# A change to a kernel

A Trainium2 kernel in Tile. Each change is traced through the code before it is run; then its result is given, and at the end why.

## The inputs

From the reference program:

~~~python
D_MODEL = 1024
BATCH = 1
SEQ = 256
DEPTH = 2
PLE_DIM = 256
D_FF = 2752
M_HEADS = 4
M_HEAD_DIM = 256
M_WIDTH = M_HEADS * M_HEAD_DIM
M_CHUNK = 64
CONV_K = 4
A_Q_HEADS = 16
A_KV_HEADS = 4
A_HEAD_DIM = 64
A_GROUP = A_Q_HEADS // A_KV_HEADS
A_WIDTH = A_Q_HEADS * A_HEAD_DIM
A_KV_WIDTH = A_KV_HEADS * A_HEAD_DIM
WINDOW = 128
A_BLOCK = 128
EPS = 1e-6
N_IN = 4 * M_WIDTH + 2 * M_HEADS + A_WIDTH + 2 * A_KV_WIDTH + 2 * D_MODEL
kernel_name = "hybrid_mlstm_swa_macaron_ple"
_drawn_inputs = setup_inputs
def setup_inputs(seed: int = 0) -> dict:
    key = jax.random.key(seed)
    ks = jax.random.split(key, 32)
    def w(k, fan_in, fan_out, scale=1.0):
        return jax.random.normal(k, (DEPTH, fan_in, fan_out), jnp.float32) * (scale * fan_in ** -0.5)
    def gain(k, n):
        return 1.0 + 0.05 * jax.random.normal(k, (DEPTH, n), jnp.float32)
    f_bias = jnp.linspace(3.0, 6.0, M_HEADS, dtype=jnp.float32)[None, :] + 0.1 * jax.random.normal(ks[10], (DEPTH, M_HEADS), jnp.float32)
    return {
        "x": jax.random.normal(ks[0], (BATCH, SEQ, D_MODEL), jnp.float32),
        "p": jax.random.normal(ks[1], (DEPTH, BATCH, SEQ, PLE_DIM), jnp.float32),
        "ffn1_norm": gain(ks[2], D_MODEL),
        "ffn1_w_gate": w(ks[3], D_MODEL, D_FF),
        "ffn1_w_up": w(ks[4], D_MODEL, D_FF),
        "ffn1_w_down": w(ks[5], D_FF, D_MODEL, 0.5),
        "mix_norm": gain(ks[6], D_MODEL),
        "w_in": w(ks[7], D_MODEL, N_IN),
        "m_conv_w": jax.random.normal(ks[8], (DEPTH, CONV_K, 2 * M_WIDTH), jnp.float32) * (CONV_K ** -0.5),
        "m_conv_b": 0.02 * jax.random.normal(ks[9], (DEPTH, 2 * M_WIDTH), jnp.float32),
        "m_igate_b": 0.1 * jax.random.normal(ks[11], (DEPTH, M_HEADS), jnp.float32),
        "m_fgate_b": f_bias,
        "m_out_norm": gain(ks[12], M_WIDTH),
        "a_q_norm": gain(ks[13], A_HEAD_DIM),
        "a_k_norm": gain(ks[14], A_HEAD_DIM),
        "a_sinks": 0.5 * jax.random.normal(ks[15], (DEPTH, A_Q_HEADS), jnp.float32),
        "w_branch_m": w(ks[16], M_WIDTH, D_MODEL),
        "w_branch_a": w(ks[17], A_WIDTH, D_MODEL),
        "w_out": w(ks[18], D_MODEL, D_MODEL, 0.5),
        "ffn2_norm": gain(ks[19], D_MODEL),
        "ffn2_w_gate": w(ks[20], D_MODEL, D_FF),
        "ffn2_w_up": w(ks[21], D_MODEL, D_FF),
        "ffn2_w_down": w(ks[22], D_FF, D_MODEL, 0.5),
        "ple_norm": gain(ks[23], D_MODEL),
        "ple_gate_w": w(ks[24], D_MODEL, D_MODEL),
        "ple_proj_w": w(ks[25], PLE_DIM, D_MODEL, 0.5),
    }
def setup_inputs(seed=0):
    import zlib
    import numpy as np
    out = dict(_drawn_inputs(seed))
    spreads = {}
    factors = {'ffn1_norm': 3.786,
     'mix_norm': 3.174,
     'm_conv_b': 46.192,
     'm_igate_b': 200.0,
     'm_out_norm': 5.676,
     'a_q_norm': 8.0,
     'a_k_norm': 8.0,
     'a_sinks': 56.852,
     'ffn2_norm': 4.157,
     'ple_norm': 37.663}
    for name, (base, spread) in spreads.items():
        noise = np.random.default_rng([zlib.crc32(name.encode()), seed]).standard_normal(out[name].shape)
        drawn = base * np.exp(spread * noise) if base else spread * noise
        out[name] = __import__('jax').numpy.asarray(drawn.astype(out[name].dtype))
    for name, factor in factors.items():
        out[name] = (out[name] * factor).astype(out[name].dtype)
    return out
~~~

## The kernel

This version passes the check below. Parts that the changes do not touch are left out, as marked.

~~~python
# ... lines 1 to 5 stand in the diff
from concourse.engine_type import EngineType
from concourse.masks import make_identity
from concourse._compat import with_exitstack
F32 = mybir.dt.float32
F32R = mybir.dt.float32r
BF16 = mybir.dt.bfloat16
AF = mybir.ActivationFunctionType
# ... lines 13 to 15 left out
P = 128
D = 1024
T = 256
NT = T // P
KT = D // P
DEPTH = 2
F = 2752
NB = 512
# ... lines 24 to 26 left out
AQ, AKV, AG, AD = 16, 4, 4, 64
EPS = 1e-6
NEG = -1e30
# ... lines 30 to 45 stand in the diff
        self.wp = pool("w", RING)
        self.slots = pool("slots", 22)
        self.gp = pool("g", 1)
        self.sc = pool("sc", 5)
        self.small = pool("small", 6)
# ... lines 51 to 73 stand in the diff
        self.advance(chain)
# ... lines 75 to 98 stand in the diff
        nc.vector.memset(self.mhalf, -0.5)
        self.h = [c.tile([P, D], F32, name=f"h{t}") for t in range(NT)]
        self.ones = c.tile([MH, P], F32, name="ones")
        nc.vector.memset(self.ones, 1.0)
        def mask(out, base, step, channel):
            nc.gpsimd.memset(out, 0.0)
            nc.gpsimd.affine_select(out=out, in_=out, compare_op=ALU.is_ge, fill=NEG, base=base,
# ... lines 106 to 111 left out
    def load(self, parts, *copies):
        self.pending.append((parts, copies))
        return parts
    def columns(self, src, p=None):
        _, k, n = src.shape
        run = QU // n
        view = lambda raw: raw[:, : k * n].rearrange("p (k n) -> p k n", k=k)
        return self.load([Part(i * n, min(run, k - i), n) for i in range(0, k, run)], (view, src))
    def unit(self, w, c0, n=NB):
        src = w[:, c0 : c0 + n].rearrange("(k p) n -> p k n", p=P)
        k = min(KT, HU // n)
        return sum((self.columns(src[:, i : i + k, :]) for i in range(0, KT, k)), [])
# ... lines 124 to 157 stand in the diff
        mm(ps, xh, wl, start=False, stop=False, **kw)
        mm(ps, xl, wh, start=False, stop=stop, **kw)
    def project(self, units, xT, base, use, apart=0):
        units = [[(sum(q.k for q in unit[:i]), part) for i, part in enumerate(unit)] for unit in units]
        todo = [(n, k0, part) for n, unit in enumerate(units) for k0, part in unit]
        cut = apart if apart > 0 else len(todo) + apart if apart < 0 else 0
        first, second = todo[:cut], todo[cut:]
        both = lambda items: [(x, t) for x in items for t in range(NT)]
        single = lambda items: [(x, t) for t in range(NT) for x in items]
        order = single(first) + both(second) if apart >= 0 else both(first) + single(second)
# ... lines 168 to 197 stand in the diff
                    mm(o, part.hi[:, k, cc], xT[0](kk), start=kk == 0 and c % 2 == 0, stop=False, **kw)
                    mm(o, part.hi[:, k, cc], xT[1](kk), start=False, stop=False, **kw)
                    mm(o, part.lo[:, k, cc], xT[0](kk), start=False, stop=kk == KT - 1, **kw)
                kk += 1
            self.drop(part)
        return ps
    def split(self, hi, lo, src):
        self.nc.scalar.copy(hi, src)
        self.nc.vector.tensor_tensor(lo, src, hi.bitcast(F32), op=ALU.subtract)
    def transposes(self, src, n):
        ps = self.bank("tp")
        for j in range(n):
            self.nc.tensor.transpose(ps[:, j * P : (j + 1) * P], src[:, j * P : (j + 1) * P], self.ident)
        return ps[:, : n * P].rearrange("p (j t) -> p j t", j=n)
    def to_T(self, src, xT, k0, t, n=4):
        ps = self.transposes(src, n)
# ... lines 214 to 224 stand in the diff
        return g
    def sumsq(self, t, n, ss):
        junk = self.scr("sq")
        self.nc.scalar.activation(junk, self.h[t][:, n * NB : (n + 1) * NB], AF.Square, scale=1.0 / 32.0,
# ... lines 229 to 246 stand in the diff
        nc, ssq, g = self.nc, {}, []
        def prepare():
            if following is not None:
                g.append(self.gain(following[0]))
                following[2]()
        def then(n, t, y):
            hv = self.h[t][:, n * NB : (n + 1) * NB]
            nc.vector.scalar_tensor_tensor(hv, y, scale, hv, op0=ALU.mult, op1=ALU.add)
            if following is None:
                nc.sync.dma_start(self.out[0, t * P : (t + 1) * P, n * NB : (n + 1) * NB], hv)
                return
            if n == 0:
# ... lines 259 to 265 stand in the diff
        prepare, then = sink
        nk = (F + P - 1) // P
        rest = F - (nk - 1) * P
        low = slice(0, rest)
        hT = self.new_T("hid", nk)
        units = [self.unit(wg, 0), self.unit(wu, 0)]
        def by_token():
            sg = {}
            def use(n, t, ps):
                if n == 0:
                    sg[t] = self.scr("sg")
# ... lines 277 to 289 stand in the diff
        def silu(ps, p=slice(0, P)):
            out = [self.scr("sg")[p, : x.shape[-1]] for x in ps]
            for o, x in zip(out, ps):
                nc.scalar.activation(o, x[p], AF.Silu)
            return out
        def by_feature(c0, n):
# ... lines 296 to 302 stand in the diff
                return lambda raw: raw[:, : KT * P].rearrange("p (k n) -> p k n", k=KT)[:, :, i * rest : (i + 1) * rest]
            unit = self.load([Part(0, KT, P)], *[(half(i), w[:, c0:].rearrange("(k p) n -> p k n", p=P))
# ... lines 305 to 311 stand in the diff
        last_features(F - rest)
        down = []
        for k0 in range(0, nk - 2, 2):
            down += self.columns(wd[k0 * P : (k0 + 2) * P, :].rearrange("(k p) n -> p k n", p=P))
        down += self.load([Part(0, 1, D), Part(D, 1, D, low)], (lambda raw: raw[:, :D], wd[(nk - 2) * P : (nk - 1) * P, :]),
                          (lambda raw: raw[low, D:], wd[(nk - 1) * P :, :]))
        def down_run():
            prepare()
# ... lines 320 to 346 stand in the diff
        prepare, then = sink
        pT = self.new_T("pT", 2)
        pp = []
        wp = self.columns(a["ple_proj_w"][l].rearrange("(k p) n -> p k n", p=P))
        wg = self.pair(a["ple_gate_w"][l], 0)
        def run():
            prepare()
            for t in range(NT):
                self.to_T(self.p[l][:, t, :], pT, 0, t, 2)
            ps = {(t, n): self.bank("pp") for t in range(NT) for n in range(2)}
            for k in range(2):
                for t in range(NT):
                    self.tick()
                    self.need(wp[k])
                    tok = slice(t * P, (t + 1) * P)
# ... lines 362 to 370 left out
            def use(n, t, ps):
                sg = self.scr("sg")
                nc.scalar.activation(sg, ps, AF.Sigmoid)
                nc.vector.tensor_tensor(sg, sg, pp[t][:, n * NB : (n + 1) * NB], op=ALU.mult)
                then(n, t, sg)
            self.project(wg, xT, "pg", use, apart=8)
        self.jobs.append(run)
    def mix(self, l, xT, sink):
        nc, a = self.nc, self.a
        w_in = a["w_in"][l]
        prepare, then = sink
        half = lambda n: slice(n * NB, (n + 1) * NB)
        att, rec = Swa(self, l), Mlstm(self, l, xT)
        ga, og, gm = [], rec.og, []
        groups = []
        def job(units, xT, base, use, before=None, **kw):
            def run():
                if before is not None:
                    before()
                self.project(units, xT, base, use, **kw)
            self.jobs.append(run)
        self.preludes[l] = lambda: (self.per_feature(l), rec.prepare(w_in), att.prepare())
        def before_q():
# ... lines 394 to 403 stand in the diff
        job(self.pair(w_in, C_V), xT, "v", rec.values)
        def gate(c0, out, gain=None, done=None):
            g = []
            def before():
                out.extend(self.slot("gate") for _ in range(NT))
                if gain is not None:
                    g.append(self.gain(gain))
            def use(n, t, ps):
                o = out[t][:, half(n)]
                nc.scalar.activation(o, ps, AF.Tanh, scale=0.5)
                if g:
                    nc.vector.scalar_tensor_tensor(o, o, 1.0, g[0][:, half(n)], op0=ALU.add, op1=ALU.mult)
                    done.add((t, n))
# ... lines 417 to 431 left out
        for hp in range(MH // 2):
            for part in range(2):
                rec.qk_job(w_in, part, hp)
# ... lines 435 to 438 left out
        mT = self.new_T("mT")
        def use_m(n, t, ps):
# ... lines 441 to 447 stand in the diff
        nc, a = self.nc, self.a
        nc_t = 2 * D // P
        rows = self.small.tile([P, P], F32, tag="rows", bufs=1, name=self.name("rows"))
# ... lines 451 to 453 left out
        for i, key in enumerate(("a_q_norm", "a_k_norm")):
# ... lines 455 to 460 left out
        ps = self.bank("tp")
# ... lines 462 to 466 left out
    def run(self, stages=None):
# ... lines 468 to 479 left out
        first = xT = self.new_T("uT")
# ... lines 481 to 483 left out
        for i, (_, block, scale, _) in enumerate(plan):
            following = None
            if i + 1 < len(plan):
                following = (plan[i + 1][0], self.new_T("uT"), lambda l=plan[i + 1][3]: self.preludes.get(l, int)())
            block(xT, self.sink(scale, following))
            xT = following and following[1]
        with self.tc.manual_schedule(engines={EngineType.PE, EngineType.Activation, EngineType.DVE}):
            self.prefetch()
            self.preludes.get(plan[0][3], int)()
            for l in range(DEPTH):
                self.p[l] = self.const.tile([P, NT, 2 * P], F32, name=f"p{l}")
                nc.sync.dma_start(self.p[l], a["p"][l, 0].rearrange("(t p) n -> p t n", p=P))
            ss = [self.col("ss", 2) for _ in range(NT)]
            for t in range(NT):
# ... lines 498 to 504 stand in the diff
                self.tick()
class Mlstm:
    def __init__(self, tr, l, xT):
# ... lines 508 to 514 stand in the diff
        nc.sync.dma_start(raw, w_in[:, C_IF : C_IF + 2 * MH].rearrange("(k p) n -> p k n", p=P))
        self.raw = raw
        self.bias = []
        for key in ("m_igate_b", "m_fgate_b"):
            b = tr.small.tile([MH, 1], F32, tag=key, bufs=2, name=tr.name(key))
            nc.sync.dma_start(b, tr.a[key][self.l][:, None])
            self.bias.append(b)
    def gate_weights(self):
        tr, nc = self.tr, self.nc
# ... lines 524 to 530 left out
        tr, nc = self.tr, self.nc
        w = self.wif
        ps = tr.bank("if")[:, :T]
# ... lines 534 to 538 left out
    def scans(self, ps):
        tr, nc = self.tr, self.nc
        G = [tr.scr("gates")[:MH].rearrange("h (r t) -> h r t", r=2) for _ in range(3)]
        I, LF, Fs, A, M, m = (G[r // 2][:, r % 2, :] for r in range(6))
        e, a0x = A, I[:, :P]
        nM = tr.small.tile([MH, T + P], F32, tag="nM", bufs=1, name=tr.name("nM"))
        nc.vector.tensor_scalar(I, ps[:MH], self.bias[0], None, op0=ALU.add)
        nc.scalar.copy(LF, ps[32 : 32 + MH])
        nc.vector.tensor_scalar(LF, LF, self.bias[1], None, op0=ALU.add)
# ... lines 548 to 554 stand in the diff
            nc.vector.tensor_tensor_scan(Fs[:, b], tr.ones, LF[:, b], 0.0, op0=ALU.mult, op1=ALU.add)
        nc.vector.tensor_tensor(A, I, Fs, op=ALU.subtract)
# ... lines 557 to 560 left out
        nc.vector.tensor_scalar(a0x, A[:, blk[0]], Fs[:, P - 1 : P], None, op0=ALU.add)
        nc.vector.tensor_scalar(nM[:, :T], M, -1.0, None, op0=ALU.mult)
# ... lines 563 to 569 stand in the diff
        self.cols = tr.small.tile([P, 5, MH], F32, tag="gcols", bufs=1, name=tr.name("gcols"))
        nc.vector.tensor_copy(self.cols, pc.rearrange("p (i h) -> p i h", i=5))
        self.em = tr.small.tile([P, NT, MH], F32, tag="em", bufs=1, name=tr.name("em"))
        nc.scalar.activation(self.em, self.cols[:, 3:5, :], AF.Exp, scale=-1.0)
    def values(self, n, t, ps):
        tr = self.tr
        if n == 0:
            for part in range(2):
                v = tr.slot("v", F32R).rearrange("p (h n) -> p h n", h=MH)
                self.nc.gpsimd.memset(v[:, :, MD : MD + 1].bitcast(F32), 1.0 - part)
                self.nc.gpsimd.memset(v[:, :, MD + 1 :].bitcast(F32), 0.0)
                self.v[t, part] = v
        s = (slice(None), slice(2 * n, 2 * n + 2), slice(0, MD))
        tr.split(self.v[t, 0][s], self.v[t, 1][s], ps.rearrange("p (h n) -> p h n", h=2))
    def qk_job(self, w_in, part, hp):
        c0 = part * D + hp * NB
        unit = self.tr.unit(w_in, c0)
        def run():
            for i, ps in enumerate(self.tr.project_T(unit, self.xT, "z")):
                self.tr.start(self.conv(ps, part, 2 * hp + i, c0 // P + 2 * i))
        self.tr.jobs.append(run)
    def conv(self, ps, part, hd, f):
        tr, nc = self.tr, self.nc
        ps = ps.rearrange("p (c t) -> p c t", c=2)
        acc = tr.scr("cv").rearrange("p (c t) -> p c t", c=2)
# ... lines 595 to 607 stand in the diff
        if part == 0:
            self.q[hd] = hl
        else:
            self.chains.append(tr.later(self.head(hd, self.q[hd], hl)))
    def decays(self):
        tr, nc = self.tr, self.nc
        N = T + P
        for hd in range(MH):
            ps = tr.bank("wt")[:, :N]
            nc.tensor.matmul(ps, tr.ident[:MH, hd : hd + 1].to_broadcast([MH, P]), self.nM, start=True, stop=False,
                             skip_group_check=True)
            for o in (slice(0, P), slice(T, N)):
                nc.tensor.matmul(ps[:, o], tr.identb, tr.mask_st, start=False, stop=True, skip_group_check=True)
            if hd % 2 == 0:
                two = tr.slot("w")[:, : 2 * N].rearrange("p (h t) -> p h t", h=2)
            w = two[:, hd % 2, :]
            for i in range(3):
# ... lines 625 to 634 stand in the diff
        first = True
        for s, tt, o in spans:
            ss = slice(s * P, (s + 1) * P)
            for c in range(2):
                for x, y in ((0, 0), (0, 1), (1, 0)):
                    nc.tensor.matmul(sp[:, o], k[x][:, c, ss], q[y][:, c, tt], start=first, stop=c == 1 and x == 1,
                                     skip_group_check=True)
                    first = False
        w = tr.scr("ws")[:, :N]
# ... lines 644 to 652 stand in the diff
            pairs = [(0, slice(0, P))] if t == 0 else [(0, slice(P, T)), (1, slice(T, N))]
            for i, (s, o) in enumerate(pairs):
                tr.mm3(num[t], pt[:, 0, o], pt[:, 1, o], v[s, 0][:, hd, :], v[s, 1][:, hd, :], i == 0,
                       i == len(pairs) - 1)
        den = {}
        for t in range(NT):
            den[t], r[t], ss[t] = tr.col("den"), tr.col("rd"), tr.col("sm")
            pd = num[t][:, MD : MD + 1]
            nc.vector.tensor_tensor(den[t], pd, self.em[:, t, hd : hd + 1], op=ALU.max)
            nc.vector.scalar_tensor_tensor(den[t], pd, -1.0, den[t], op0=ALU.mult, op1=ALU.max)
# ... lines 663 to 679 stand in the diff
    def __init__(self, tr, l):
# ... lines 681 to 687 stand in the diff
        nc.sync.dma_start(self.sink, a["a_sinks"][l][None, :].to_broadcast([P, AQ]))
    def begin(self):
        tr, nc = self.tr, self.nc
        for s in range(NT):
            v = tr.slot("vpad", F32R)[:, : 2 * NB].rearrange("p (x h d) -> p x h d", x=2, h=AKV)
            nc.gpsimd.memset(v.bitcast(F32), 0.0)
            for part in range(2):
                self.vpad[s, part] = v[:, part]
        self.kT = tr.slot("kT", F32R)[:, : 4 * T].rearrange("p (x b t) -> p x b t", x=2, b=2)
        self.nsink = tr.small.tile([P, AQ], F32, tag="nsink", bufs=2, name=tr.name("nsink"))
        nc.vector.tensor_scalar(self.nsink, self.sink, -1.0, None, op0=ALU.mult)
    def rms(self, ps, n):
        tr, nc = self.tr, self.nc
        sq, ss, r = tr.scr("sq")[:, : n * AD], tr.col("s8", 8)[:, :n], tr.col("r8", 8)[:, :n]
        nc.scalar.activation(sq, ps, AF.Square, scale=1.0 / 8.0)
        nc.vector.tensor_reduce(ss, sq.rearrange("p (h d) -> p h d", d=AD), axis=AX.X, op=ALU.add)
        nc.vector.tensor_scalar(ss, ss, EPS, None, op0=ALU.add)
        tr.power(r, ss)
        return r
    def put(self, hi, lo, src, gain):
        self.nc.scalar.mul(hi, src, gain)
        self.nc.vector.scalar_tensor_tensor(lo, src, gain, hi.bitcast(F32), op0=ALU.mult, op1=ALU.subtract)
    def keys(self, t, ps):
# ... lines 711 to 717 stand in the diff
        for g in range(2):
            v = ps[:, n:].rearrange("p (b g d) -> p b g d", g=2, d=AD)[:, :, g, :]
            o = [self.vpad[t, part].rearrange("p (b g) d -> p b g d", g=2)[:, :, g, g * AD : (g + 1) * AD]
# ... lines 721 to 732 stand in the diff
                qn.rearrange("p (j g d) -> p g j d", g=2, d=AD)[:, g],
# ... lines 734 to 750 stand in the diff
        rows = slice(g * AD, (g + 1) * AD)
        tok = slice(t * P, (t + 1) * P)
        hd = slice(4 * (2 * p + g), 4 * (2 * p + g) + 4)
        pr = tr.slot("pr")[:, : 4 * S].rearrange("p (j s) -> p j s", j=4)
        mx, den, es = tr.col("mx", 4), tr.col("dn", 4), tr.col("es", 4)
        def scores(j0):
            ps = tr.bank("sc").rearrange("p (j s) -> p j s", j=per)
            mask = tr.band[:, 2 * P - S :]
            nc.tensor.matmul(ps, tr.identb, mask[:, None, :].to_broadcast([P, per, S]), start=True, stop=False,
                             skip_group_check=True)
            for j in range(per):
                for x, y in ((0, 0), (0, 1), (1, 0)):
                    nc.tensor.matmul(ps[:, j, :], self.qT[x](4 * p + j0 + j, tok, p=rows), self.kT[rows, y, p, :S],
                                     start=False, stop=x == 1, skip_group_check=True)
            return ps
        def weights(j0, ps):
            js = slice(j0, j0 + per)
            nc.vector.tensor_reduce(mx[:, js], ps, axis=AX.X, op=ALU.max)
            nc.vector.scalar_tensor_tensor(mx[:, js], mx[:, js], -0.125, self.nsink[:, hd][:, js], op0=ALU.mult,
                                           op1=ALU.min)
            for j in range(per):
# ... lines 772 to 818 stand in the diff
_INS = ["x", "p", "ffn1_norm", "ffn1_w_gate", "ffn1_w_up", "ffn1_w_down", "mix_norm", "w_in", "m_conv_w", "m_conv_b",
        "m_igate_b", "m_fgate_b", "m_out_norm", "a_q_norm", "a_k_norm", "a_sinks", "w_branch_m", "w_branch_a",
        "w_out", "ffn2_norm", "ffn2_w_gate", "ffn2_w_up", "ffn2_w_down", "ple_norm", "ple_gate_w", "ple_proj_w"]
def kernel(**inputs):
    import numpy as np
    import concourse.bacc as bacc
    from concourse.bass_utils import run_bass_kernel_spmd
    nc = bacc.Bacc("TRN2", target_bir_lowering=False, num_devices=1)
    arrays, args = {}, {}
    for name in _INS:
        arr = np.ascontiguousarray(inputs[name])
        arrays[f"in_{name}_dram"] = arr
        args[name] = nc.dram_tensor(f"in_{name}_dram", arr.shape, mybir.dt.from_np(arr.dtype), kind="ExternalInput").ap()
# ... lines 832 to 836 left out
~~~

## The check

Each version is built for the chip and then run in the instruction-level simulator with its race detector on. The run must end, and the outputs must be finite and agree with the reference within bounds. A version can fail by a data race, a semaphore race, a deadlock, NaN or inf, wrong values, a read of memory that it has not written, or a refusal by the build. The simulator fills memory that was never written with NaN and refuses most reads of bytes that still belong to an earlier tile. Tile gives a tile its slot at its first write; tiles of one tag take their slots in the order in which the code first writes them, while other ready work may be reordered; a deadlock over slots is found when the kernel is built. The race detector takes semaphore waits and drains, with what follows from them, as order. Queue order serves between TensorE's matmuls and transposes, except in the row-tile case below; on another engine it does not order a compute instruction's write after an earlier compute instruction's read, whatever the distance. It also counts as data races, when nothing orders them, two engines on one PSUM bank and 32-partition quadrant, reads included; two matmuls from different row tiles of one tiling mode into one bank and quadrant; and two Pool instructions in which different Q7 cores both read or both write the same 16 partitions, the cores being counted from each operand's start partition. A wait on an engine's compute instruction covers its earlier compute instructions. Most reads of SBUF or PSUM bytes last written under another tensor's name are refused, padding included.

## Change 1, to the kernel above

~~~diff
--- before.py
+++ after.py
@@ -1,5 +1,6 @@
 from collections import deque
 from contextlib import ExitStack
+from math import prod
 import concourse.bass as bass
 import concourse.tile as tile
 from concourse import mybir
@@ -30,16 +31,85 @@
 RAW = 2
 RING = 8
 LATE = 4
+ACTIVE = 3
+AHEAD = 0.7
 VW = MD + 2
 SLOT = MH * VW
 C_V, C_O, C_IF, C_AQ, C_AKV, C_GM, C_GA = 2048, 3072, 4096, 4104, 5128, 5640, 6664
 class Part:
     def __init__(self, c0, k, n, p=slice(0, P)):
         self.c0, self.k, self.n, self.p = c0, k, n, p
-        self.hi = self.lo = None
+        self.hi = self.lo = self.ready = None
+class Clock:
+    COST = {"tensor": (0.0, 1 / 2400), "scalar": (0.06, 1 / 1120), "vector": (0.06, 1 / 960), "gpsimd": (1.0, 1 / 960)}
+    SYNC = 0.15
+    DMA = (2.0, 2.9)
+    def __init__(self):
+        self.t = dict.fromkeys(self.COST, 0.0)
+        self.stage, self.dma = None, 0.0
+    @property
+    def now(self):
+        return self.t["tensor"]
+    def begin(self, **ready):
+        outer = self.stage
+        self.stage = {**(outer or {}), **ready}
+        return outer
+    def end(self, outer):
+        done = self.done()
+        self.stage = outer
+        return done
+    def done(self):
+        return max((self.stage or {}).values(), default=self.now)
+    def charge(self, engine, n):
+        stage = self.stage or {}
+        others = [d for e, d in stage.items() if e != engine and (engine not in stage or e == "scalar")]
+        fixed, per = self.COST[engine]
+        start = max([self.t[engine], self.now] + others)
+        self.t[engine] = start + fixed + n * per
+        if self.stage is not None:
+            self.stage[engine] = self.t[engine] + self.SYNC
+    def wait(self, ready):
+        self.t["tensor"] = max(self.now, ready)
+    def load(self, ready):
+        latency, width = self.DMA
+        self.dma = max(self.dma, ready, self.now) + width
+        return self.dma + latency
+class Timed:
+    def __init__(self, clock, name, engine):
+        self.clock, self.name, self.engine = clock, name, engine
+    def __getattr__(self, op):
+        issue = getattr(self.engine, op)
+        def call(*args, **kw):
+            aps = [x for x in (*args, *kw.values()) if hasattr(x, "shape")]
+            size = lambda x: prod(x.shape[1:])
+            self.clock.charge(self.name, size(aps[0]) if self.name == "tensor" else max(map(size, aps)))
+            return issue(*args, **kw)
+        return call
+class Core:
+    def __init__(self, clock, nc):
+        for name in clock.COST:
+            setattr(self, name, Timed(clock, name, getattr(nc, name)))
+        self.sync = nc.sync
+class XT:
+    def __init__(self, tr, base, nk):
+        def part():
+            tiles = [tr.slot(base, F32R)[:, : 4 * T].rearrange("p (k t) -> p k t", k=4) for _ in range(0, nk, 4)]
+            return lambda k, tok=slice(0, T), n=None, p=slice(0, P): (
+                tiles[k // 4][p, k % 4, tok] if n is None else tiles[k // 4][p, k % 4 : k % 4 + n, tok])
+        self.tr, self.hi, self.lo, self.writers = tr, part(), part(), []
+    def __getitem__(self, i):
+        return (self.hi, self.lo)[i]
+    def written(self, chain, k0, n, *ts):
+        self.writers.append((chain, range(k0, k0 + n), ts))
+    def wait(self, k, *ts):
+        for chain, ks, at in self.writers:
+            if k in ks and set(at) & set(ts):
+                self.tr.finish(chain)
 class Trunk:
     def __init__(self, ctx, tc, a, out):
-        self.tc, self.nc, self.a, self.out = tc, tc.nc, a, out
+        self.tc, self.a, self.out = tc, a, out
+        self.clock = Clock()
+        self.nc = Core(self.clock, tc.nc)
         pool = lambda name, bufs, **k: ctx.enter_context(tc.tile_pool(name=name, bufs=bufs, **k))
         self.const = pool("const", 1)
         self.rawp = pool("raw", RAW)
@@ -51,23 +121,26 @@
         self.psum = pool("psum", 8, space=PSUM)
         self.n = 0
         self.jobs, self.bg = [], []
-        self.pending, self.loaded, self.live = deque(), deque(), 0
+        self.pending, self.loaded = deque(), deque()
+        self.free, self.raws = deque([0.0] * RING), deque([0.0] * RAW)
         self.consts()
     def name(self, base):
         self.n += 1
         return f"{base}{self.n}"
     def tick(self):
         for chain in list(self.bg):
-            self.advance(chain)
+            if chain[1] <= self.clock.now:
+                self.advance(chain)
         self.feed()
     def advance(self, chain):
-        chain[1] -= 1
-        if chain[1] <= 0:
-            chain[1] = next(chain[0], 0)
-            if not chain[1]:
-                self.bg.remove(chain)
+        if chain not in self.bg:
+            return
+        outer = self.clock.begin()
+        if next(chain[0], self) is self:
+            self.bg.remove(chain)
+        chain[1] = self.clock.end(outer)
     def later(self, chain):
-        self.bg.append([chain, 1])
+        self.bg.append([chain, self.clock.done()])
         return self.bg[-1]
     def start(self, chain):
         chain = self.later(chain)
@@ -75,24 +148,26 @@
         return chain
     def finish(self, chain):
         while chain in self.bg:
+            self.clock.wait(chain[1])
             self.advance(chain)
-    def defer(self, ticks, fn, *args):
+    def defer(self, fn, *args):
         def chain():
-            yield ticks
             fn(*args)
-        self.start(chain())
+            return
+            yield
+        return self.later(chain())
     def slot(self, base, dtype=F32):
         return self.slots.tile([P, SLOT], dtype, tag="S", name=self.name(base))
     def scr(self, base, dtype=F32):
         return self.sc.tile([P, NB], dtype, tag="sc", name=self.name(base))
     def col(self, base, n=1):
-        return self.small.tile([P, n], F32, tag=f"c{n}", name=self.name(base))
+        return self.small.tile([P, n], F32, tag=f"c{n}", bufs=16, name=self.name(base))
     def bank(self, base):
         return self.psum.tile([P, NB], F32, tag="ps", name=self.name(base))
     def consts(self):
         nc, c = self.nc, self.const
         self.ident = c.tile([P, P], F32, name="ident")
-        make_identity(nc, self.ident)
+        make_identity(self.tc.nc, self.ident)
         self.identb = c.tile([P, P], BF16, name="identb")
         nc.vector.tensor_copy(self.identb, self.ident)
         self.mhalf = c.tile([P, 32], F32, name="mhalf")
@@ -124,34 +199,39 @@
     def pair(self, w, c0):
         return [self.unit(w, c0), self.unit(w, c0 + NB)]
     def prefetch(self):
-        nc = self.nc
         while self.pending and len(self.loaded) < RAW:
             parts, copies = self.pending.popleft()
             raw = self.rawp.tile([P, HU], F32, tag="raw", name=self.name("raw"))
             for view, src in copies:
-                nc.sync.dma_start(view(raw), src)
-            self.loaded.append((raw, deque(parts)))
-    def feed(self):
+                self.nc.sync.dma_start(view(raw), src)
+            self.loaded.append((raw, deque(parts), self.clock.load(self.raws.popleft())))
+    def feed(self, must=False):
         self.prefetch()
-        if not self.loaded or self.live == RING:
+        clock = self.clock
+        if not self.loaded or not self.free:
             return
-        raw, parts = self.loaded[0]
+        raw, parts, arrival = self.loaded[0]
+        if not must and max(self.free[0], arrival, clock.t["scalar"] - AHEAD, clock.t["vector"] - AHEAD) > clock.now:
+            return
+        outer = clock.begin(dma=max(self.free.popleft(), arrival))
         part = parts.popleft()
-        if not parts:
-            self.loaded.popleft()
         p, w = part.p, part.k * part.n
         hi = self.wp.tile([P, QU], F32R, tag="wh", name=self.name("wh"))[:, :w]
         lo = self.wp.tile([P, QU], F32R, tag="wl", name=self.name("wl"))[:, :w]
         self.split(hi[p], lo[p], raw[p, part.c0 : part.c0 + w])
         part.hi, part.lo = (x.rearrange("p (k n) -> p k n", k=part.k) for x in (hi, lo))
-        self.live += 1
+        part.ready = clock.end(outer)
+        if not parts:
+            self.loaded.popleft()
+            self.raws.append(part.ready)
     def need(self, part):
         while part.hi is None:
-            assert self.live < RING
-            self.feed()
+            assert self.free
+            self.feed(True)
+        self.clock.wait(part.ready)
     def drop(self, part):
         part.hi = part.lo = None
-        self.live -= 1
+        self.free.append(self.clock.now)
     def mm3(self, ps, xh, xl, wh, wl, start, stop, **kw):
         mm = self.nc.tensor.matmul
         mm(ps, xh, wh, start=start, stop=False, **kw)
@@ -168,30 +248,34 @@
         uses = {id(part): NT for _, _, part in todo}
         ps = {}
         for (n, k0, part), t in order:
-            self.tick()
-            self.need(part)
             if k0 == 0:
-                ps[n, t] = self.bank(base)[:, : part.n]
+                ps[n, t] = None
             tok = slice(t * P, (t + 1) * P)
             for k in range(part.k):
                 kk = k0 + k
+                self.tick()
+                self.need(part)
+                xT.wait(kk, t)
+                if ps[n, t] is None:
+                    ps[n, t] = self.bank(base)[:, : part.n]
                 self.mm3(ps[n, t], xT[0](kk, tok), xT[1](kk, tok), part.hi[:, k, :], part.lo[:, k, :], kk == 0,
                          kk == KT - 1)
             uses[id(part)] -= 1
             if not uses[id(part)]:
                 self.drop(part)
             if kk == KT - 1:
-                use(n, t, ps[n, t])
+                self.defer(use, n, t, ps[n, t])
     def project_T(self, unit, xT, base):
         m = unit[0].n // P
         ps = [self.bank(base)[:, : min(2, m - c) * T] for c in range(0, m, 2)]
         kk = 0
         for part in unit:
-            self.need(part)
             for k in range(part.k):
                 for c in range(m):
-                    if (kk * m + c) * 3 % 12 == 0:
+                    if (kk * m + c) * 3 % 6 == 0:
                         self.tick()
+                        self.need(part)
+                        xT.wait(kk, *range(NT))
                     cc, o = slice(c * P, (c + 1) * P), ps[c // 2][:, c % 2 * T : (c % 2 + 1) * T]
                     kw = dict(skip_group_check=True)
                     mm = self.nc.tensor.matmul
@@ -214,11 +298,9 @@
         tok = slice(t * P, (t + 1) * P)
         self.split(xT[0](k0, tok, n), xT[1](k0, tok, n), ps)
     def new_T(self, base, nk=KT):
-        def part():
-            tiles = [self.slot(base, F32R)[:, : 4 * T].rearrange("p (k t) -> p k t", k=4) for _ in range(0, nk, 4)]
-            return lambda k, tok=slice(0, T), n=None, p=slice(0, P): (
-                tiles[k // 4][p, k % 4, tok] if n is None else tiles[k // 4][p, k % 4 : k % 4 + n, tok])
-        return part(), part()
+        return XT(self, base, nk)
+    def later_T(self, src, xT, k0, t, n=4):
+        xT.written(self.defer(self.to_T, src, xT, k0, t, n), k0, n, t)
     def gain(self, vec):
         g = self.gp.tile([P, D], F32, tag="g", name=self.name("g"))
         self.nc.sync.dma_start(g, vec[None, :].to_broadcast([P, D]))
@@ -229,18 +311,18 @@
                                   accum_out=ss[:, n : n + 1])
     def power(self, out, x):
         self.nc.gpsimd.tensor_tensor(out, x, self.mhalf[:, : x.shape[-1]], op=ALU.pow)
-    def norm(self, t, ss, g, xT, ticks):
+    def norm(self, t, ss, g, xT):
         nc = self.nc
         ms, r = self.col("ms"), self.col("r")
         nc.vector.scalar_tensor_tensor(ms, ss[:, 0:1], EPS, ss[:, 1:2], op0=ALU.add, op1=ALU.add)
         self.power(r, ms)
-        yield ticks[0]
+        yield
         xn = []
         for n in range(2):
             xn.append(self.scr("xn"))
             s = slice(n * NB, (n + 1) * NB)
             nc.vector.scalar_tensor_tensor(xn[n], self.h[t][:, s], r, g[:, s], op0=ALU.mult, op1=ALU.mult)
-        yield ticks[1]
+        yield
         for n in range(2):
             self.to_T(xn[n], xT, n * 4, t)
     def sink(self, scale, following):
@@ -259,7 +341,7 @@
                 ssq[t] = self.col("ss", 2)
             self.sumsq(t, n, ssq[t])
             if n == 1:
-                self.start(self.norm(t, ssq[t], g[0], following[1], (1, 2)))
+                following[1].written(self.start(self.norm(t, ssq[t], g[0], following[1])), 0, KT, t)
         return prepare, then
     def ffn(self, xT, wg, wu, wd, sink):
         nc = self.nc
@@ -277,13 +359,13 @@
                     nc.scalar.activation(sg[t], ps, AF.Silu)
                 else:
                     nc.vector.tensor_tensor(sg[t], sg[t], ps, op=ALU.mult)
-                    self.defer(2, self.to_T, sg[t], hT, 0, t)
+                    self.later_T(sg[t], hT, 0, t)
             self.project(units, xT, "gu", use, apart=6)
         self.jobs.append(by_token)
         def swiglu(pg, pu, k, p=slice(0, P)):
             for g, u in zip(pg, pu):
                 nc.vector.tensor_tensor(g, g, u, op=ALU.mult)
-            yield 1
+            yield
             for i, x in enumerate(pg):
                 n = x.shape[-1] // T
                 self.split(hT[0](k + 2 * i, n=n, p=p), hT[1](k + 2 * i, n=n, p=p), x.rearrange("p (k t) -> p k t", k=n))
@@ -296,7 +378,7 @@
             g, u = self.unit(wg, c0, n), self.unit(wu, c0, n)
             def run():
                 sg = silu(self.project_T(g, xT, "pg"))
-                self.start(swiglu(sg, self.project_T(u, xT, "pu"), c0 // P))
+                hT.written(self.start(swiglu(sg, self.project_T(u, xT, "pu"), c0 // P)), c0 // P, n // P, *range(NT))
             self.jobs.append(run)
         def last_features(c0):
             def half(i):
@@ -305,7 +387,7 @@
                                                  for i, w in enumerate((wg, wu))])
             def run():
                 ps = self.project_T(unit, xT, "gu")
-                self.start(swiglu(silu(ps, low), [x[rest:] for x in ps], nk - 1, low))
+                hT.written(self.start(swiglu(silu(ps, low), [x[rest:] for x in ps], nk - 1, low)), nk - 1, 1, *range(NT))
             self.jobs.append(run)
         for c0 in range(NB, F - rest, NB):
             by_feature(c0, min(NB, F - rest - c0))
@@ -320,27 +402,27 @@
             acc = {(t, n): self.bank("dn") for t in range(NT) for n in range(2)}
             def tile_mm(t, n, k):
                 q = down[k].p
+                hT.wait(k, t)
                 tok, s = slice(t * P, (t + 1) * P), slice(n * NB, (n + 1) * NB)
                 self.mm3(acc[t, n], hT[0](k, tok, p=q), hT[1](k, tok, p=q), down[k].hi[q, 0, s], down[k].lo[q, 0, s],
                          k == 0, k == nk - 1)
             late = nk - LATE
             for k in range(late):
                 for t in range(NT):
-                    self.tick()
-                    self.need(down[k])
                     for n in range(2):
+                        self.tick()
+                        self.need(down[k])
                         tile_mm(t, n, k)
                 self.drop(down[k])
             for t in range(NT):
                 for n in range(2):
                     for k in range(late, nk):
-                        if (k - late) % 2 == 0:
-                            self.tick()
+                        self.tick()
                         self.need(down[k])
                         tile_mm(t, n, k)
                         if (t, n) == (NT - 1, 1):
                             self.drop(down[k])
-                    then(n, t, acc[t, n])
+                    self.defer(then, n, t, acc[t, n])
         self.jobs.append(down_run)
     def ple(self, l, xT, sink):
         nc, a = self.nc, self.a
@@ -394,10 +476,10 @@
             self.feature_columns()
             rec.gate_weights()
             att.begin()
-        job(self.pair(w_in, C_AQ), xT, "q", lambda *x: self.start(att.queries(*x)), before_q, apart=6)
+        job(self.pair(w_in, C_AQ), xT, "q", lambda *x: att.inputs.append(self.start(att.queries(*x))), before_q, apart=6)
         keys = self.unit(w_in, C_AKV)
         def run():
-            self.project([keys], xT, "kv", lambda n, t, ps: self.start(att.keys(t, ps)))
+            self.project([keys], xT, "kv", lambda n, t, ps: att.inputs.append(self.start(att.keys(t, ps))))
             groups.append(self.later(att.groups(groups)))
             rec.log_gates()
         self.jobs.append(run)
@@ -441,7 +523,7 @@
             mg = self.scr("mg")
             nc.vector.scalar_tensor_tensor(mg, gm[t][:, half(n)], 1.0, ps, op0=ALU.add, op1=ALU.mult)
             nc.vector.tensor_tensor(mg, mg, ga[t][:, half(n)], op=ALU.add)
-            self.defer(2, self.to_T, mg, mT, n * 4, t)
+            self.later_T(mg, mT, n * 4, t)
         job(self.pair(a["w_branch_m"][l], 0), rec.hmT, "ym", use_m, lambda: [self.finish(c) for c in rec.chains])
         job(self.pair(a["w_out"][l], 0), mT, "yo", then, prepare, apart=-4)
     def per_feature(self, l):
@@ -498,7 +580,7 @@
                 for n in range(2):
                     self.sumsq(t, n, ss[t])
             for t in range(NT):
-                self.finish(self.later(self.norm(t, ss[t], g, first, (1, 1))))
+                first.written(self.start(self.norm(t, ss[t], g, first)), 0, KT, t)
             for run in self.jobs:
                 run()
             while self.bg:
@@ -508,7 +590,7 @@
         self.tr, self.nc, self.l, self.xT = tr, tr.nc, l, xT
         self.og, self.og_done, self.v, self.w, self.chains = [], set(), {}, [], []
         self.hmT = tr.new_T("hmT")
-        self.q, self.turn = {}, 0
+        self.q, self.begun, self.turn = {}, 0, 0
     def prepare(self, w_in):
         tr, nc = self.tr, self.nc
         raw = tr.small.tile([P, KT, 2 * MH], F32, tag="wif", bufs=1, name=tr.name("wif"))
@@ -548,7 +630,7 @@
         nc.vector.scalar_tensor_tensor(e, LF, -1.0, LF, op0=ALU.mult, op1=ALU.max)
         nc.scalar.activation(e, e, AF.Exp, scale=-1.0)
         nc.scalar.activation(e, e, AF.Ln, bias=1.0)
-        yield 2
+        yield
         nc.vector.scalar_tensor_tensor(LF, LF, 0.0, e, op0=ALU.min, op1=ALU.subtract)
         blk = [slice(b * P, (b + 1) * P) for b in range(NT)]
         for b in blk:
@@ -563,7 +645,7 @@
         nc.vector.tensor_scalar(nM[:, T:], M[:, blk[1]], -1.0, None, op0=ALU.mult)
         self.nM = nM
         rows = (A[:, blk[0]], a0x, A[:, blk[1]], m[:, blk[0]], m[:, blk[1]])
-        yield 2
+        yield
         pc = tr.bank("tp")[:, : 5 * MH]
         for i, r in enumerate(rows):
             nc.tensor.transpose(pc[:, i * MH : (i + 1) * MH], r, tr.ident[:MH, :MH])
@@ -595,13 +677,15 @@
         taps = [[tr.conv_w(k, f + c) for k in range(5)] for c in range(2)]
         for c, w in enumerate(taps):
             nc.scalar.activation(acc[:, c, :], ps[:, c, :], AF.Identity, bias=w[4], scale=w[3])
-        for s in (1, 2, 3):
-            for c, w in enumerate(taps):
+        for c, w in enumerate(taps):
+            yield
+            for s in (1, 2, 3):
                 o = acc[:, c, s:]
                 nc.vector.scalar_tensor_tensor(o, ps[:, c, : T - s], w[3 - s], o, op0=ALU.mult, op1=ALU.add)
-        yield 1
+        yield
         y = tr.scr("cy")
         nc.scalar.activation(y, acc.rearrange("p c t -> p (c t)"), AF.Silu)
+        yield
         hl = tr.slot("qk", F32R)[:, : 2 * NB].rearrange("p (x n) -> p x n", x=2)
         tr.split(hl[:, 0], hl[:, 1], y)
         hl = [hl[:, x].rearrange("p (c t) -> p c t", c=2) for x in range(2)]
@@ -625,10 +709,12 @@
                 o = slice(i * P, (i + 1) * P)
                 nc.scalar.activation(w[:, o], ps[:, o], AF.Exp, bias=self.cols[:, i, hd : hd + 1])
             self.w.append(w)
-            yield 2
+            yield
     def head(self, hd, q, k):
         tr, nc, v = self.tr, self.nc, self.v
-        yield 2
+        yield
+        while self.begun < hd or len(self.w) <= hd:
+            yield
         spans = ((0, slice(0, T), slice(0, T)), (1, slice(P, T), slice(T, T + P)))
         N = T + P
         sp = tr.bank("st")[:, :N]
@@ -644,9 +730,10 @@
         nc.vector.scalar_tensor_tensor(w, sp, 1.0 / 16.0, self.w[hd], op0=ALU.mult, op1=ALU.mult)
         pt = tr.slot("mp", F32R)[:, : 2 * N].rearrange("p (x n) -> p x n", x=2)
         tr.split(pt[:, 0], pt[:, 1], w)
-        yield 2
+        self.begun += 1
+        yield
         while self.turn < hd or any((t, hd // 2) not in self.og_done for t in range(NT)):
-            yield 1
+            yield
         num, r, ss = {}, {}, {}
         for t in range(NT):
             num[t] = tr.bank("num")[:, :VW]
@@ -663,17 +750,17 @@
             nc.vector.reciprocal(r[t], den[t])
             nc.vector.tensor_scalar(den[t], r[t], 1.0 / 16.0, None, op0=ALU.mult)
             nc.scalar.activation(tr.scr("hm")[:, :MD], num[t][:, :MD], AF.Square, scale=den[t], accum_out=ss[t])
-        yield 1
+        yield
         for t in range(NT):
             nc.vector.tensor_scalar(ss[t], ss[t], EPS, None, op0=ALU.add)
             tr.power(den[t], ss[t])
-        yield 1
+        yield
         for t in range(NT):
             nc.vector.scalar_tensor_tensor(r[t], den[t], 0.5, r[t], op0=ALU.mult, op1=ALU.mult)
             o = self.og[t][:, hd * MD : (hd + 1) * MD]
             nc.vector.scalar_tensor_tensor(o, num[t][:, :MD], r[t], o, op0=ALU.mult, op1=ALU.mult)
         self.turn += 1
-        yield 2
+        yield
         for t in range(NT):
             tr.to_T(self.og[t][:, hd * MD : (hd + 1) * MD], self.hmT, 2 * hd, t, 2)
 class Swa:
@@ -681,7 +768,7 @@
         self.tr, self.nc = tr, tr.nc
         self.l = l
         self.haT = self.qT = tr.new_T("qT")
-        self.vpad = {}
+        self.vpad, self.inputs = {}, []
     def prepare(self):
         tr, nc, a, l = self.tr, self.nc, self.tr.a, self.l
         self.sink = tr.small.tile([P, AQ], F32, tag="sink", bufs=2, name=tr.name("sink"))
@@ -711,7 +798,7 @@
         tr, nc = self.tr, self.nc
         n = AKV * AD
         r = self.rms(ps[:, :n], AKV)
-        yield 1
+        yield
         kn = tr.scr("kn")[:, :n]
         nc.vector.tensor_tensor(kn.rearrange("p (h d) -> p h d", d=AD), ps[:, :n].rearrange("p (h d) -> p h d", d=AD),
                                 r[:, :, None].to_broadcast([P, AKV, AD]), op=ALU.mult)
@@ -721,12 +808,12 @@
                  for part in range(2)]
             tr.split(o[0], o[1], v)
         tok = slice(t * P, (t + 1) * P)
-        yield 2
+        yield
         self.put(self.kT[:, 0, :, tok], self.kT[:, 1, :, tok], tr.transposes(kn, 2), tr.gk)
     def queries(self, p, t, ps):
         tr, nc = self.tr, self.nc
         r = self.rms(ps, 8)
-        yield 1
+        yield
         qn = tr.scr("qn")
         for g in range(2):
             nc.vector.tensor_tensor(
@@ -734,17 +821,19 @@
                 ps.rearrange("p (g j d) -> p g j d", g=2, d=AD)[:, g],
                 r[:, 4 * g : 4 * g + 4, None].to_broadcast([P, 4, AD]), op=ALU.mult)
         tok = slice(t * P, (t + 1) * P)
-        yield 2
+        yield
         self.put(self.qT[0](4 * p, tok, 4), self.qT[1](4 * p, tok, 4), tr.transposes(qn, 4), tr.gq)
     def groups(self, chains):
-        out = {}
-        yield 4
+        tr, acc = self.tr, {}
+        while len(self.inputs) < 3 * NT or any(c in tr.bg for c in self.inputs):
+            yield
         for t in range(NT):
             for p in range(2):
                 for g in range(2):
-                    chains.append(self.tr.start(self.group(t, p, g, out)))
-                    yield 2 + t
-    def group(self, t, p, g, out):
+                    while sum(c in tr.bg for c in chains) > ACTIVE:
+                        yield
+                    chains.append(tr.start(self.group(t, p, g, acc)))
+    def group(self, t, p, g, acc):
         tr, nc = self.tr, self.nc
         S = (t + 1) * P
         per = NB // S
@@ -772,47 +861,36 @@
                 i = j0 + j
                 nc.scalar.activation(pr[:, i, :], ps[:, j, :], AF.Exp, scale=0.125, bias=mx[:, i : i + 1],
                                      accum_out=den[:, i : i + 1])
-        def transposed(s):
-            ps = tr.bank("tp")
-            for j in range(4):
-                nc.tensor.transpose(ps[:, j * P : (j + 1) * P], pr[:, j, s * P : (s + 1) * P], tr.ident)
-            return ps
-        def parts(ps):
-            o = tr.slot("ptd", F32R)[:, : 2 * NB].rearrange("p (x n) -> p x n", x=2)
-            tr.split(o[:, 0], o[:, 1], ps)
-            return o
-        ps = {}
         for j0 in range(0, 4, per):
-            ps[j0] = scores(j0)
-            if j0:
-                weights(j0 - per, ps[j0 - per])
-            yield 1
-        weights(j0, ps[j0])
+            ps = scores(j0)
+            yield
+            weights(j0, ps)
         nc.vector.tensor_tensor(es, mx, self.sink[:, hd], op=ALU.add)
         nc.scalar.activation(es, es, AF.Exp)
-        yield 1
+        yield
         nc.vector.tensor_tensor(den, den, es, op=ALU.add)
         nc.vector.reciprocal(den, den)
         for j in range(4):
             nc.vector.tensor_scalar(pr[:, j, :], pr[:, j, :], den[:, j : j + 1], None, op0=ALU.mult)
-        yield 1
-        ps, ptd = {}, {}
+        yield
+        if (t, p) not in acc:
+            acc[t, p] = [tr.bank("ha"), 0]
+        total = 2 * (t + 1)
         for s in range(t + 1):
-            ps[s] = transposed(s)
-            if s:
-                ptd[s - 1] = parts(ps[s - 1])
-            yield 1
-        ptd[t] = parts(ps[t])
-        yield 1
-        if g == 0:
-            out[p] = tr.bank("ha")
-        for s in range(t + 1):
-            tr.mm3(out[p], self.vpad[s, 0][:, 2 * p + g, :], self.vpad[s, 1][:, 2 * p + g, :], ptd[s][:, 0],
-                   ptd[s][:, 1], g + s == 0, g == 1 and s == t)
-            yield 1
-        if g == 1:
-            tr.split(self.haT[0](4 * p, tok, 4), self.haT[1](4 * p, tok, 4),
-                     out[p].rearrange("p (j t) -> p j t", j=4))
+            ps = tr.bank("tp")
+            for j in range(4):
+                nc.tensor.transpose(ps[:, j * P : (j + 1) * P], pr[:, j, s * P : (s + 1) * P], tr.ident)
+            yield
+            ptd = tr.slot("ptd", F32R)[:, : 2 * NB].rearrange("p (x n) -> p x n", x=2)
+            tr.split(ptd[:, 0], ptd[:, 1], ps)
+            yield
+            out, n = acc[t, p]
+            acc[t, p][1] += 1
+            tr.mm3(out, self.vpad[s, 0][:, 2 * p + g, :], self.vpad[s, 1][:, 2 * p + g, :], ptd[:, 0], ptd[:, 1],
+                   n == 0, n == total - 1)
+        if n == total - 1:
+            yield
+            tr.split(self.haT[0](4 * p, tok, 4), self.haT[1](4 * p, tok, 4), out.rearrange("p (j t) -> p j t", j=4))
 @with_exitstack
 def tile_trunk(ctx: ExitStack, tc: tile.TileContext, a, out, stages=None):
     Trunk(ctx, tc, a, out).run(stages)
~~~

### Trace

1. Hunks in order.
- Header: `prod` import, `ACTIVE`, `AHEAD`, `Part.ready`, and classes `Clock`, `Timed`, `Core`, `XT`.
- Trunk: a build-time clock replaces tick counts, and `live` becomes the deques `free` (8) and `raws` (2). `col` gets `bufs=16`, and `make_identity` takes the bare nc.
- `feed`, `need`, `drop`: same `wh`/`wl` rings with modelled times.
- `project`: ticks per k, takes its bank late, defers `use`. `project_T` ticks twice as often. Readers call `xT.wait`.
- `norm`, `sink`, `ffn`: numberless yields and `written` records. `down_run` defers `then`.
- `mix`, `Mlstm`, `Swa`: `inputs`, `begun`, conv taps looped c outside s, polling yields, groups limited by `ACTIVE`, one counted `ha` bank per (t, p).

2. Wrapper. `aps = [x for x in (*args, *kw.values()) if hasattr(x, "shape")]`. Can it change an instruction? It forwards `issue(*args, **kw)` unchanged. `nc.vector.memset(self.mhalf, -0.5)` offers one shaped object, and a matmul has its output first. `Core` carries tensor, scalar, vector, gpsimd and sync, which covers every printed `self.nc` use. `self.clock` exists before `consts()`. Operands, dtypes and engines therefore stay as they were.

3. Weight ring. Does `need` meet `assert self.free`? Which parts are live depends on QU, whose definition is left out. `Part(0, 1, D), Part(D, 1, D, low)` fits QU = 1024 and HU = 2048, so a 512-column unit has four parts with k = 2. For `apart=6`, six parts stay for t = 1 and the last two make eight. That is RING exactly: the seventh and eighth feeds pop the last two entries, then drops return them. In `down_run` the last four stay until `(NT - 1, 1)`, which also fits. For raw, `prefetch` pops `raws` only with fewer than two entries loaded, and exhaustion pops `loaded` and appends to `raws` together. The counts agree.

4. Deferred `use` and missing writers. `wait` sees only chains already registered. Take the last `use_m(1, 1)` of `ym`: `defer` stores `clock.done()`, and with no stage open that is `now`. The next job, `yo`, executes `self.tick()` before `xT.wait(kk, t)`. That tick finds `chain[1] <= now`, runs `use_m`, and `later_T` records range 4..7 for t = 1. Only then is k = 0 checked. At kk = 4 the record exists and `finish` issues the transposes. The same holds across `down_run` to `project`: the tick runs `then(1, 1)`, which starts `norm` and records it over all KT. In `project_T`, `(kk * m + c) * 3 % 6` is 0 at the first trip, so its tick also comes first. `tile_mm` follows a tick too. This suspicion ends at those ticks.

5. Gain tile with one buffer. The `ple` run calls `prepare()` before any tick, so the new `g` DMA is written in code before the old norm reads its `g`. Each sink keeps its own list, so the wrong gain is not read. For slots, the new DMA waits until the old readers finish. Those readers need no new `g`; SP is not in the manually ordered engines, so ready raw loads can pass. No cycle is visible here.

6. Scratch, five slots. Initial norms: both are started, then each second stage writes two `xn`, four together. `sumsq` junk is consumed earlier. In `ple`, `sg` plus t = 0's two `xn` plus junk is four. Scans hold `G[0]`, `G[1]`, then `G[2]` in stage 1. The last keys chains can hold two `kn`, and 3 + 2 = 5. `sq` of the second keys chain comes before its own `kn`, so that is also five at most. Query chains are long finished after roughly sixteen kv ticks. Conv: two `acc` and one or two `y`, plus transient `ws` or `hm`, fit.

7. Polling chains. `finish` advances one chain alone, so could a finish of `groups` or a head spin at build time? The controller spins only if group chains are active when finished directly. Its inputs are 4 queries + 2 keys = `3 * NT`, met early in the v job. Three groups run together, since the controller is itself counted: `sum > 3` stops, so it starts at a sum of 3 or less. One 512-column mm3 is 0.64 us in the clock, and a pair job is 32 of them, about 20 us. Eight groups at roughly 8 to 12 us, three abreast, end near 35 us. The attention branch job lies in omitted lines, but the v and gate work before it likely gives more ticks. Heads are finished in `rec.chains` order, which is the order of `turn` and `begun`. The missing job order keeps some doubt.

8. Head input. `while self.begun < hd or len(self.w) <= hd` guards `self.w[hd]`, and `og_done` guards `og`. Convs for a head pair were started in order with equal stages, so the chain append order stays hd 0, 1, 2, 3. The q half comes from an earlier job.

9. Shared `ha` bank. With t = 1, total = 4 and the two g chains may interleave. Each mm3 takes its n from the shared count and then increments: 0, 1, 2, 3. Only n = 0 carries `start`, only n = 3 carries stop. All write the whole bank, so the written bits that the Trainium skill's PSUM page describes are set by the first and added to later. The vpad g halves are zero-padded. The split into `haT`, which is `qT`, follows n = 3. By then both g chains have issued their scores on that (p, tok), so no query is lost.

10. PSUM slots, eight. During the v job: two project banks, a deferred one, three group banks (score or tp), two `ha` banks. That is up to eight, and a straggler could make a third `ha`. Group chains spend several of their stages holding no score/tp bank, so the full sum is not reached on most trips. In the qk phase: two project, two conv, two `num`, one transient. That is seven, if groups are over by then. This is tight but closes under step 7's timing.

11. The S tag, 22 slots. uT 4, qT 4, v 4, vpad 2, kT 1 make 15. `w` adds 2, a gate pair 2, and three `pr` 3, giving 22; `ptd` would push past it if the groups last into the gate's first write. The old group kept up to two `ptd` per t = 1 chain through similar job positions; the new one keeps one. The placement of `decays` is in omitted lines, so the exact maximum cannot be formed. Deadlock remains the main risk.

12. Space and values. `col` grows by ten small padded slots for each width, about 1.3 KiB over four widths. Conv taps keep order s = 1, 2, 3 for each c, so its arithmetic is unchanged.

13. Weighing. No certain fault was found. The riskiest new access is a reader of `xT` after a deferred producer, closed by `self.tick()` standing before `xT.wait(kk, t)`. The forecast is a pass; if it fails, a slot or bank cycle would be the likely form.

Verdict before the run: it passes the check (chance of passing: 66 in 100).

### Result

The version passed the check.

## Why change 1 passed

A near version deadlocked:

~~~text
DeadlockException: Deadlock detected!
Tile g813_4582 (needed by I-4583, InstDMACopy from kernel.py::306) is waiting for a slot of tag 'g' of pool 'g' (bufs=1); all of that tag's slots are held by g633_3549.
Tile raw486_2612 (needed by I-2613, InstDMACopy from kernel.py::206) is waiting for a slot of tag 'raw' of pool 'raw' (bufs=2); all of that tag's slots are held by raw427_2280, raw467_2501.
Tile es460_2445 (needed by I-2499, InstTensorTensor from kernel.py::86) is waiting for a slot of tag 'c4' of pool 'small' (bufs=6); all of that tag's slots are held by dn449_2408, dn454_2426, dn459_2444, es450_2409, es455_2427, mx458_2443.
[cut]
~~~

From that version to this one:

~~~diff
--- before.py
+++ after.py
@@ -162,5 +162,5 @@
         return self.sc.tile([P, NB], dtype, tag="sc", name=self.name(base))
     def col(self, base, n=1):
-        return self.small.tile([P, n], F32, tag=f"c{n}", name=self.name(base))
+        return self.small.tile([P, n], F32, tag=f"c{n}", bufs=16, name=self.name(base))
     def bank(self, base):
         return self.psum.tile([P, NB], F32, tag="ps", name=self.name(base))
~~~

The easiest place to break was the `c4` tag. Each `group` takes three such tiles, `mx, den, es`. `groups` keeps three of them running: the controller is in its own list, and it stops while `sum(c in tr.bg for c in chains) > ACTIVE`. That allows up to 9 live `c4` tiles. `col` now asks for `bufs=16`, which covers 9.

The near version left the tag at the pool's 6. Its message has `es460_2445` waiting while `dn449`, `es450`, `dn454`, `es455`, `mx458` and `dn459` hold all six slots. By their names these are likely tiles of three groups in flight, the third already holding `mx` and `den`.

The blocked instruction is a TensorTensor, which fits `tensor_tensor(es, mx, self.sink[:, hd], op=ALU.add)`. The older `den` tiles are released only after `tensor_scalar(pr[:, j, :], ...)`. That is also a vector instruction, in an engine whose order `manual_schedule` fixes, and likely stands behind the blocked one. The waits on `raw486` and `g813` are likely consequences.

The rule comes from the code and the message: a tag needs slots for the tile of a blocked first write and for every live tile with an access that stands behind that write in a fixed order. The earlier kernel passed with 6 because its groups were spaced by `yield 2 + t`.

On a chip. No chip run of this version is shown, and a pass in the simulator leaves that open.

The trace in hindsight. The forecast was right, but the trace did not close the risk that mattered. Step 7 correctly counted three groups together. Step 12 treated `col` only as space; neither multiplied three groups by `mx, den, es` to get 9 against 6 or 16. 

The result settles, for this build, the bank doubt of step 10, the slot doubt of step 11 and the spin doubt of step 7. Step 7's "8 to 12 us" per group is a guess, and it and step 11 rest partly on left-out job order. Step 10 leans on step 7's timing. Step 11 named slot deadlock as the main risk, the right kind but on tag `S` rather than `c4`. The passing version has neither failure.

To carry over. When a change lets several generator chains run at once under a fixed engine order, multiply the chains in flight by the tiles each holds per tag, small column tiles included, and compare with that tag's `bufs`.
